# A change to a kernel

A Trainium2 kernel in Tile for eight cores. Each change is traced through the code before it is run; then its result is given, and at the end why.

## The inputs

From the reference program:

~~~python
D_MODEL = 1024
BATCH = 1
SEQ = 128
DEPTH = 1
DEC_BATCH = 1
DEC_SEQ = 512
PAST_LEN = 128
GRID_W = 64
HEAD_DIM = 64
N_HEADS = D_MODEL // 128
N_KV_HEADS = N_HEADS // 4
KV_GROUP = N_HEADS // N_KV_HEADS
ATTN_CH = N_HEADS * HEAD_DIM
KV_CH = N_KV_HEADS * HEAD_DIM
CONV_CH = D_MODEL // 2
CONV_WIDTH = 31
POOL_WINDOWS = (2, 4, 8, 16)
POOL_GROUPS = 4
POOL_CH = D_MODEL // 2
POOL_GROUP_CH = POOL_CH // POOL_GROUPS
FOURIER_HEADS = 4
FOURIER_CH = D_MODEL // 2
FOURIER_HEAD_CH = FOURIER_CH // FOURIER_HEADS
MIX_WIDTH = ATTN_CH + CONV_CH + POOL_CH + FOURIER_CH
IN_COLS = ATTN_CH + 2 * KV_CH + 2 * CONV_CH + POOL_CH + FOURIER_CH
N_EXPERT_GROUPS = 4
EXPERTS_PER_GROUP = 4
N_EXPERTS = N_EXPERT_GROUPS * EXPERTS_PER_GROUP
TOP_K_IN_GROUP = 2
EXPERT_FF = D_MODEL // 4
ROPE_THETA = 10000.0
ROPE_PAIRS_PER_AXIS = HEAD_DIM // 4
Q_BLOCK = 128
EPS = 1e-6
N_MOD = 6
kernel_name = 'hybrid_flow_prefix_trunk_step'
~~~

The reference program's inputs, by name, type and shape, before any split over the cores:

~~~text
x_prompt: bfloat16 [1, 128, 1024]
x_sample: bfloat16 [1, 512, 1024]
cache_k: bfloat16 [1, 1, 128, 2, 64]
cache_v: bfloat16 [1, 1, 128, 2, 64]
c: bfloat16 [1, 1024]
c_ctx: bfloat16 [1024]
w_ada: bfloat16 [1, 1024, 6144]
b_ada: bfloat16 [1, 6144]
norm_mix: bfloat16 [1, 1024]
norm_ffn: bfloat16 [1, 1024]
w_in: bfloat16 [1, 1024, 2816]
w_out: bfloat16 [1, 2048, 1024]
q_norm: bfloat16 [1, 64]
k_norm: bfloat16 [1, 64]
conv_w: bfloat16 [1, 31, 512]
conv_b: bfloat16 [1, 512]
conv_ln_g: bfloat16 [1, 512]
conv_ln_b: bfloat16 [1, 512]
pool_w: bfloat16 [1, 4, 128, 128]
pool_scale: bfloat16 [1, 512]
router_group_w: bfloat16 [1, 1024, 4]
router_group_b: bfloat16 [1, 4]
router_expert_w: bfloat16 [1, 1024, 16]
router_expert_b: bfloat16 [1, 16]
moe_w_gate: bfloat16 [1, 16, 1024, 256]
moe_w_up: bfloat16 [1, 16, 1024, 256]
moe_w_down: bfloat16 [1, 16, 256, 1024]
final_norm: bfloat16 [1024]
~~~

## The kernel

This version passes the check below. Parts that the changes do not touch are left out, as marked.

~~~python
import numpy as np
import ml_dtypes
from concourse import mybir, bass
from concourse.libnrt import get_dma_mask_from_physical
from concourse.replica_groups import PhysicalAddress, logical_to_physical_core_id
BF = mybir.dt.bfloat16
F32 = mybir.dt.float32
F16 = mybir.dt.float16
I32 = mybir.dt.int32
AF = mybir.ActivationFunctionType
OP = mybir.AluOpType
AX = mybir.AxisListType
G8 = [list(range(8))]
U32 = mybir.dt.uint32
ET = mybir.EngineType
CAP = 24
def input_shard_spec():
    return {}
def _dbg(nc, name, ap, dt=None):
    pass
def _tables():
    t = {}
    t["identf"] = np.eye(128, dtype=np.float32)
    row = np.repeat(np.arange(8), 64).astype(np.float32)
    col = np.tile(np.arange(64), 8).astype(np.float32)
# ... lines 26 to 30 left out
    M = np.zeros((8, 128, 4352), np.float32)
    N = np.zeros((8, 128, 256), np.float32)
    F = np.zeros((8, 128, 4), np.float32)
    def dft(n):
        a = (np.outer(np.arange(n), np.arange(n)) % n) * (2 * np.pi / n)
        return np.cos(a), np.sin(a)
    for c in range(8):
        m1, m2 = {}, {}
        for L in (128, 512):
# ... lines 40 to 47 left out
            else:
                C, S = dft(L)
# ... lines 50 to 54 left out
        if c >= 4:
            C, S = dft(128)
# ... lines 57 to 69 left out
def kernel(tc, ins, outs):
    nc = tc.nc
    V, A, P, T, D = nc.vector, nc.scalar, nc.gpsimd, nc.tensor, nc.sync
# ... lines 73 to 80 left out
    with tc.sbuf_pool(name="sb", bufs=1) as sb, tc.psum_pool(name="ps", bufs=1) as psp, \
            tc.manual_schedule(engines={ET.PE, ET.Activation, ET.DVE, ET.Pool, ET.SP}):
        ctr = [0]
        def til(shape, dt, name, bufs=1, tag=None):
            return sb.tile(shape, dt, name=name, tag=tag or name, bufs=bufs)
        def ps(tag, dt=F32):
            ctr[0] += 1
            n = 1024 if tag[0] == "A" else 512
            return psp.tile([128, n if dt == F32 else 2 * n], dt, name=f"{tag}_{ctr[0]}", tag=tag, bufs=1)
        def mm(out, l, r, st, sp):
            T.matmul(out, lhsT=l, rhs=r, start=st, stop=sp)
        def tt(out, a, b, op, e=None):
            (e or V).tensor_tensor(out=out, in0=a, in1=b, op=op)
        def stt(out, a, s, b, o0, o1):
            V.scalar_tensor_tensor(out=out, in0=a, scalar=s, in1=b, op0=o0, op1=o1)
        def ts(out, a, s1, s2, o0, o1, e=None):
            (e or V).tensor_scalar(out=out, in0=a, scalar1=s1, scalar2=s2, op0=o0, op1=o1)
        def act(out, a, f, **k):
            A.activation(out=out, in_=a, func=f, **k)
        def cp(out, a, e=None):
            (e or V).tensor_copy(out=out, in_=a)
        def red(out, a, op=OP.add, **k):
            V.tensor_reduce(out=out, in_=a, axis=AX.X, op=op, **k)
        def rsqrt(y, v, a, between=()):
            between = list(between)
            def gap():
                if between:
                    between.pop(0)()
# ... lines 109 to 113 left out
            for _ in range(2):
                tt(a, y, y, OP.mult)
                gap()
                stt(a, a, -0.5, v, OP.mult, OP.mult)
                gap()
                stt(y, a, 1.5, y, OP.add, OP.mult)
                gap()
            while between:
                gap()
        def rsqrt_p(y, v):
            P.tensor_tensor(out=y, in0=v, in1=nhalf[0:y.shape[0], 0:y.shape[1]], op=OP.pow)
        class Exchange:
            def __init__(self, *o, sems=1):
                self.o, self.inc = o, 0
                self.block = tc.collective(replica_groups=G8, shared_outs=list(o), sems=sems)
                self.cc = self.block.__enter__()
            def send(self, i, kind, pat, n=0):
                self.inc += self.cc.remote_dma_broadcast_einops(self.o[n], i, remote_sem=self.cc.sems[0], **{kind: pat})
            def wait(self):
                self.cc.wait_inc(self.cc.sems[0], self.inc, acquire=list(self.o))
                self.block.__exit__(None, None, None)
        def fill(bank, n, cols=512):
            w = ps(bank)
            for _ in range(n):
                mm(w[:, 0:cols], warm[:, 0:128], warm[:, 128:128 + cols], True, True)
        f2 = lambda ap: ap.rearrange("p a b -> p (a b)")
        f3 = lambda ap: ap.rearrange("p a b c -> p (a b c)")
        rows = lambda ap, n=128: ap.rearrange("(a b) -> a b", b=n)
        mod1 = til([128, 8, 4], F32, "mod1e")
        x_mod1 = Exchange(mod1[:])
        cnd = til([16, 128], BF, "cnd")
        D.dma_start(out=cnd[0:8, :], in_=rows(ins["c_ctx"][:]))
        A.dma_start(out=cnd[8:16, :], in_=rows(ins["c"][0, :]))
        idb = til([128, 128], BF, "idb")
        A.dma_start(out=idb[:], in_=c_idf[:])
        prm1 = til([64, 128], BF, "prm1")
        P.dma_start(out=prm1[0:8, :], in_=rows(ins["norm_mix"][0]))
        P.dma_start(out=prm1[16:64, :], in_=rows(ins["b_ada"][0]))
        P.dma_start(out=prm1[8:16, :], in_=rows(ins["norm_ffn"][0]))
        w_ada = ins["w_ada"][0].rearrange("(k p) c -> p k c", p=128)
        xt = til([128, 5, 1024], BF, "xt")
        def load_x(i):
            D.dma_start(out=xt[:, i], in_=ins["x_sample"][0, 128 * i - 128:128 * i, :] if i else ins["x_prompt"][0])
        wa1 = til([128, 8, 256], BF, "wa1")
        D.dma_start(out=wa1[:], in_=w_ada[:, :, bass.ds(pid * 256, 256)])
# ... lines 159 to 161 left out
        V.memset(warm[:], 0.0)
        wps = ps("A0")
        for _ in range(7):
            mm(wps[:, 0:512], warm[:, 0:128], warm[:, 128:640], True, True)
        dmy = til([128, 1], F32, "dmy")
        act(dmy[:], warm[:, 0:1], AF.Tanh)
        pc = ps("b0", BF)
        T.transpose(pc[:, 0:16], cnd[:], idb[0:16, 0:16])
        fill("A0", 2)
        sil = til([128, 16], F32, "sil")
        th = til([128, 16], F32, "sil_t")
        cT = til([128, 16], F32, "cT")
        act(th[:], pc[:, 0:16], AF.Tanh, scale=0.5)
        ts(cT[:], pc[:, 0:16], 0.5, 0.0, OP.mult, OP.add)
        stt(sil[:], th[:], 1.0, cT[:], OP.add, OP.mult)
        prm2 = til([64, 128], BF, "prm2")
        P.memset(prm2[:], 0.0)
        qkw = til([128, 2, 64], BF, "qkw")
        rtab = til([80, 384], F32, "rtab")
        A.dma_start(out=prm2[16:17, 0:64], in_=ins["conv_b"][0:1, bass.ds(pid * 64, 64)])
        A.dma_start(out=prm2[17:48, 0:64], in_=ins["conv_w"][0, :, bass.ds(pid * 64, 64)])
        A.dma_start(out=prm2[49:57, :], in_=rows(ins["final_norm"][:]))
        A.dma_start(out=prm2[0:8, 64:128], in_=rows(ins["conv_ln_g"][0], 64))
        A.dma_start(out=prm2[8:16, 64:128], in_=rows(ins["conv_ln_b"][0], 64))
        A.dma_start(out=prm2[48:49, :], in_=ins["pool_scale"][0:1, bass.ds((pid % 4) * 128, 128)])
        crhs = til([128, 8, 2, 2], BF, "crhs")
        silk = sil[:].rearrange("p (c k) -> p k c", c=2)
        cp(crhs[:, :, 0, :], silk)
        tt(crhs[:, :, 1, :], silk, crhs[:, :, 0, :], OP.subtract)
        idh = til([128, 128], F16, "idh")
        cp(idh[:], idb[:])
        idk = til([128, 64], BF, "idk")
        tt(idk[:], idb[:, 0:64], idb[:, 64:128], OP.add)
        def modmm(w, nb, name, bank):
            pm = ps(bank)
            for b in range(nb):
                for k in range(8):
                    mm(pm[:, 4 * b:4 * b + 4], w[:, k, b * 128:b * 128 + 128], f2(crhs[:, k]), k == 0, k == 7)
            mine = til([128, nb * 2], F32, name + "m")
            red(mine[:].rearrange("p (b c) -> p b c", c=2), pm[:, 0:4 * nb].rearrange("p (b h c) -> p b c h", h=2, c=2))
            return mine
        mod1m = modmm(wa1, 2, "mod1", "b1")
# ... lines 204 to 206 left out
        D.dma_start(out=wqkv[:, :, 0:64], in_=win[:, :, bass.ds(pid * 64, 64)])
        D.dma_start(out=wqkv[:, :, 64:128], in_=win[:, :, bass.ds((pid // 4) * 64 + 512, 64)])
        D.dma_start(out=wqkv[:, :, 128:192], in_=win[:, :, bass.ds((pid // 4) * 64 + 640, 64)])
# ... lines 210 to 212 left out
        D.dma_start(out=rope[:].rearrange("p a b c -> p (a b c)"), in_=c_rope[:])
        wagp = til([128, 8, 256], BF, "wagp")
        wag, wpf = wagp[:, :, 0:128], wagp[:, :, 128:256]
        D.dma_start(out=wagp[:, :, 0:64], in_=win[:, :, bass.ds(pid * 64 + 768, 64)])
        D.dma_start(out=wagp[:, :, 64:128], in_=win[:, :, bass.ds(pid * 64 + 1280, 64)])
        load_x(0)
        D.dma_start(out=wpf, in_=win[:, :, bass.ds(pid * 128 + 1792, 128)])
        ckv = til([128, 2, 64], BF, "ckv")
        D.dma_start(out=ckv[:, 0], in_=ins["cache_k"][0, 0, :, bass.ds(pid // 4, 1), :].rearrange("t o d -> t (o d)"))
        D.dma_start(out=ckv[:, 1], in_=ins["cache_v"][0, 0, :, bass.ds(pid // 4, 1), :].rearrange("t o d -> t (o d)"))
        pw = til([128, 128], BF, "pw")
        D.dma_start(out=pw[:], in_=ins["pool_w"][0, bass.ds(pid % 4, 1)].rearrange("o p c -> p (o c)"))
        Nt = til([128, 256], F16, "Nt")
        D.dma_start(out=Nt[:], in_=c_N[bass.ds(pid, 1)].rearrange("o p c -> p (o c)"))
        Ft = til([128, 4], F32, "Ft")
        D.dma_start(out=Ft[:], in_=c_F[bass.ds(pid, 1)].rearrange("o p c -> p (o c)"))
        wa2 = til([128, 8, 512], BF, "wa2")
        D.dma_start(out=wa2[:], in_=w_ada[:, :, bass.ds(pid * 512 + 2048, 512)])
        Mt = til([128, 4352], F16, "Mt")
        D.dma_start(out=Mt[:], in_=c_M[bass.ds(pid, 1)].rearrange("o p c -> p (o c)"))
        wout = ins["w_out"][0]
        wop = til([128, 8, 1024], BF, "wop")
        woa = til([128, 8, 1024], BF, "woa")
        for j in range(2):
            D.dma_start(out=wop[:, 4 * j:4 * j + 4], in_=wout[1024 + 512 * j:1536 + 512 * j, :].rearrange("(k p) c -> p k c", p=128))
        xown = til([80, 1024], BF, "xown")
        D.dma_start(out=xown[0:16, :], in_=ins["x_prompt"][0, bass.ds(pid * 16, 16), :])
        D.dma_start(out=xown[16:80, :], in_=ins["x_sample"][0, bass.ds(pid * 64, 64), :])
        rw = til([128, 8, 20], BF, "rw")
        D.dma_start(out=rw[:, :, 0:4], in_=ins["router_group_w"][0].rearrange("(k p) c -> p k c", p=128))
        D.dma_start(out=rw[:, :, 4:20], in_=ins["router_expert_w"][0].rearrange("(k p) c -> p k c", p=128))
        D.dma_start(out=rtab[:, 0:128], in_=c_rt[:, 0:128])
        rbias = til([80, 20], BF, "rbias")
        D.dma_start(out=rbias[:, 0:4], in_=ins["router_group_b"][0].partition_broadcast(80))
        D.dma_start(out=rbias[:, 4:20], in_=ins["router_expert_b"][0].partition_broadcast(80))
        for j in range(2):
            for g in range(2):
                D.dma_start(out=woa[64 * g:64 * g + 64, 4 * j:4 * j + 4],
                            in_=wout[512 * g + 256 * j:512 * g + 256 * j + 256, :].rearrange("(k p) c -> p k c", p=64))
        nhalf = til([128, 10], F32, "nhalf")
        P.memset(nhalf[:], -0.5)
        v1 = til([128, 5, 65], F16, "v1")
        vc = til([128, 65], BF, "vc")
        kBT = til([65, 768], F16, "kBT")
        u2 = til([128, 2, 344], BF, "u2")
        wpad = til([128, 36], F32, "wpad")
        NM = til([128, 5, 65], F16, "NM")
        ones = til([128, 128], BF, "ones")
        o512 = til([128, 128], BF, "o512")
        P.memset(ones[:], 1.0)
        P.memset(o512[:], 1.0 / 512)
        P.memset(wpad[:], 0.0)
        P.memset(v1[:], 1.0)
        P.memset(vc[:], 1.0)
        P.memset(kBT[0:64, 640:768], 0.0)
        P.memset(kBT[64:65, :], 1.0)
        P.memset(u2[:], 0.0)
        P.memset(NM[:], 0.0)
        x_mod1.send(mod1m[:], "repeat", "R p f -> S p R f")
        x_mod1.wait()
        mod2 = til([128, 8, 8], F32, "mod2e")
        x_mod2 = Exchange(mod2[:])
        P.dma_start(out=qkw[:, 0], in_=ins["q_norm"][0].partition_broadcast(128))
        P.dma_start(out=qkw[:, 1], in_=ins["k_norm"][0].partition_broadcast(128))
        P.dma_start(out=rtab[0:4, 128:384], in_=c_rt[0:4, 128:384])
        xT = til([128, 8, 640], BF, "xT")
        ss = til([128, 5], F32, "ss")
        rst = til([128, 5], F32, "rst")
        def square_act(i):
            act(til([128, 1024], BF, "junk")[:], xt[:, i], AF.Square, accum_out=ss[:, i:i + 1])
        def square_dve(i):
            jk = til([128, 1024], BF, "junk2")
            V.scalar_tensor_tensor(out=jk[:], in0=xt[:, i], scalar=1.0, in1=xt[:, i], op0=OP.mult, op1=OP.mult, accum_out=ss[:, i:i + 1])
        def x_transpose(i, pt, eng):
            for k in range(8):
                T.transpose(pt[:, k * 128:k * 128 + 128], xt[:, i, k * 128:k * 128 + 128], idb[:])
            src = pt.rearrange("p (a b) -> p a b", a=8)
            o = xT[:, :, i * 128:i * 128 + 128]
            if eng == "A":
                A.copy(out=o, in_=src)
            else:
                cp(o, src)
        prT = til([128, 128], F32, "prT")
        x_transpose(1, ps("b2", BF)[:], "V")
        pp = ps("b0", BF)
        T.transpose(pp[:, 0:64], prm1[:], idb[0:64, 0:64])
        cp(prT[:, 0:64], pp[:, 0:64])
        px2 = ps("b3", BF)
        for k in range(8):
            T.transpose(px2[:, k * 128:k * 128 + 128], xt[:, 2, k * 128:k * 128 + 128], idb[:])
        bT = prT[:, 16:64].rearrange("p (s k) -> p s k", k=8)
        md1 = til([128, 2, 8, 2], F32, "md1")
        m1v = mod1[:].rearrange("p r (b c) -> p (r b) c", c=2).rearrange("p (s k) c -> p s k c", s=2)
        tt(md1[:], m1v, bT[:, 0:2, :].unsqueeze(3).to_broadcast([128, 2, 8, 2]), OP.add)
        stt(md1[:, 1], md1[:, 1], 1.0, prT[:, 0:8].unsqueeze(2).to_broadcast([128, 8, 2]), OP.add, OP.mult)
        _dbg(nc, "md1", md1[:].rearrange("p a b c -> p (a b c)"))
        shr = til([128, 8, 2, 2], BF, "shr")
        cp(shr[:, :, 0], md1[:, 0])
        tt(shr[:, :, 1], md1[:, 0], shr[:, :, 0], OP.subtract)
        cp(xT[:, :, 256:384], px2[:].rearrange("p (a b) -> p a b", a=8))
        pgr = ps("A0")
        for i in (1, 2):
            xi = lambda k: xT[:, k, i * 128:i * 128 + 128]
            for k in range(8):
                mm(pgr[:, 512 * i - 512:512 * i - 384], xi(k), xi(k), k == 0, k == 7)
        for i in (1, 2):
            jk = til([128, 128], F32, "jk")
            V.scalar_tensor_tensor(out=jk[:], in0=pgr[:, 512 * i - 512:512 * i - 384], scalar=1.0, in1=idb[:], op0=OP.mult, op1=OP.mult,
                                   accum_out=ss[:, i:i + 1])
        wap = til([128, 8, 2, 256], BF, "wap", tag="hh")
        wqx = til([128, 8, 2, 320], BF, "wqx", tag="hl")
        xp = wqx[:, :, :, 192:320]
        def job(kind, k):
            if kind == "q":
                return [wqx[:, k, s, 0:192] for s in range(2)], wqkv[:, k]
            r = {"a": slice(0, 128), "p": slice(128, 256), "ap": slice(0, 256)}[kind]
            return [wap[:, k, s, r] for s in range(2)], wagp[:, k, r]
        def hi(kind, k, e="A"):
            o, src = job(kind, k)
            a = md1[:, 1, k, 1:2]
            if e == "A":
                act(o[0], src, AF.Copy, scale=a)
            else:
                ts(o[0], src, a, 0.0, OP.mult, OP.add, e=P if e == "P" else None)
        def lo(kind, k):
            o, src = job(kind, k)
            stt(o[1], src, md1[:, 1, k, 1:2], o[0], OP.mult, OP.subtract)
        qkv = til([128, 5, 192], F32, "qkv")
        r4 = til([4, 192], F32, "r4")
# ... lines 342 to 345 left out
        for kk in range(8):
            mm(prw[0:4, 0:192], f2(shr[:, kk]), wqkv[:, kk], kk == 0, kk == 7)
        hi("q", 0, "V")
        lo("q", 0)
        for k in range(1, 8):
            hi("q", k)
            lo("q", k)
        pa0 = ps("A0")
        pq = [None, pa0[:, 0:512], pa0[:, 512:1024], ps("b2")[:], ps("b3")[:]]
        def qkv_mm(i, k):
            for s in range(2):
                if i:
                    mm(pq[i][:, 0:192], xT[:, k, i * 128:i * 128 + 128], wqx[:, k, s, 0:192], k == 0 and s == 0, k == 7 and s == 1)
                else:
                    mm(pq[0][:, 0:192], xp[:, k, s], wqkv[:, k], k == 0 and s == 0, k == 7 and s == 1)
        def x_evac(i, pt, eng):
            (A.copy if eng == "A" else V.tensor_copy)(out=xT[:, :, i * 128:i * 128 + 128], in_=pt.rearrange("p (a b) -> p a b", a=8))
        def x_tr(i, pt):
            for k in range(8):
                T.transpose(pt[:, k * 128:k * 128 + 128], xt[:, i, k * 128:k * 128 + 128], idb[:])
        px3, px4 = ps("A1", BF)[:, 0:1024], ps("b0", BF)[:]
        for k in range(8):
            qkv_mm(1, k)
# ... lines 369 to 375 left out
        A.copy(out=r4[:], in_=prw[0:4, 0:192])
# ... lines 377 to 380 left out
        cp(qkwf[:], qkw[:], P)
        ts(qkwf[:, 0], qkwf[:, 0], 0.125, 0.0, OP.mult, OP.add, e=P)
        qkws = til([128, 2, 64], F32, "qkws")
        ev = lambda ap: ap.rearrange("p a (d two) -> p a d two", two=2)
        ts(ev(qkws[:])[:, :, :, 0], ev(qkwf[:])[:, :, :, 1], -1.0, 0.0, OP.mult, OP.add, e=P)
        cp(ev(qkws[:])[:, :, :, 1], ev(qkwf[:])[:, :, :, 0], P)
        cg = til([128, 4, 2, 64], F32, "cg")
# ... lines 388 to 393 left out
        px0 = ps("A1", BF)[:, 0:1024]
# ... lines 395 to 398 left out
        p2 = ps("b0", BF)
# ... lines 400 to 406 left out
        A.copy(out=xp[:, :, 0], in_=xp32[:])
        square_act(0)
        A.copy(out=f2(shq[:]), in_=psq[:, 0:384])
# ... lines 410 to 423 left out
        def mk_wc(p):
            tt(Wc[:, :, p], idk[:].unsqueeze(1).to_broadcast([128, 17, 64]),
               wpad[:, 1 - p:1 - p + 34].rearrange("q (m two) -> q m two", two=2)[:, :, 0:1].to_broadcast([128, 17, 64]), OP.mult, e=P)
        TS = ((1, 0, 512), (0, 512, 640))
        def proj_s(po_, o, ks):
            for k in ks:
                for s in range(2):
                    mm(po_[:, 0:512], wap[:, k, s, o:o + 128], xT[:, k, 128:640], k == 0 and s == 0, k == 7 and s == 1)
        def proj_p(po_, w):
            for k in range(8):
                for s in range(2):
                    mm(po_[:, 512:640], w[:, k], xp[:, k, s], k == 0 and s == 0, k == 7 and s == 1)
# ... lines 436 to 444 left out
        pag = ps("A1")
        proj_s(pag, 0, range(4))
        pq[0] = ps("b0")[:]
# ... lines 448 to 458 left out
        A.copy(out=v1[:, :, 0:64], in_=qkv[:, :, 128:192])
        def t2_half(j, i, e=None):
            tt(qe(t2[:, i:i + 1], j), qe(qk4[:, 1 + i:2 + i], 1 - j), qe(sg[:, i:i + 1], j), OP.mult, e=e)
# ... lines 462 to 473 left out
        KC = til([128, 2, 64], BF, "KC")
# ... lines 475 to 477 left out
        pkc = ps("A0", BF)
        T.transpose(pkc[:, 0:128], f2(KC[:]), idb[:])
        A.copy(out=kcT[:], in_=pkc[:, 0:128])
        mod2m = modmm(wa2, 4, "mod2", "b1")
        prs, prs0 = ps("b2"), ps("b0")
# ... lines 483 to 486 left out
        A.copy(out=rsb[:, 0:512], in_=prs[:])
        A.copy(out=rsb[:, 512:640], in_=prs0[:, 0:128])
        psh_ = ps("b3")
# ... lines 490 to 495 left out
        pps = ps("b2")
# ... lines 497 to 501 left out
        QA = til([128, 5, 2, 64], F16, "QA")
        KA = til([128, 5, 2, 64], F16, "KA")
        KB = til([128, 5, 64], F16, "KB")
        cp(QA[:, :, 0], qf[:, :, 0])
        A.copy(out=KA[:, :, 0], in_=qf[:, :, 1])
        A.copy(out=KA[:, :, 1], in_=qf[:, :, 1])
        tt(QA[:, :, 1], qf[:, :, 0], QA[:, :, 0], OP.subtract)
        tt(KB[:], qf[:, :, 1], KA[:, :, 0], OP.subtract)
        tg = til([64, 640], F32, "tg")
# ... lines 511 to 516 left out
        mk_wc(1)
        x_mod2.wait()
        mixr = til([128, 8, 2, 80], BF, "mixr")
        mixc = til([128, 8, 2, 80], BF, "mixc")
# ... lines 521 to 525 left out
        bx = til([128, 4, 8, 80], F32, "bx")
# ... lines 527 to 531 left out
        def mk_bx(s):
            cp(bx[:, s, :, 0:16], md2[:, s, :, 0:1].to_broadcast([128, 8, 16]), P)
            cp(bx[:, s, :, 16:80], md2[:, s, :, 1:2].to_broadcast([128, 8, 64]), P)
        qT = til([128, 640], F16, "qT")
        kT = til([128, 640], F16, "kT")
        qm = til([65, 640], F16, "qm")
        pqt = ps("b0", F16)
# ... lines 539 to 543 left out
        pkb = ps("b3", F16)
        for i in range(5):
            T.transpose(pkb[0:64, i * 128:i * 128 + 128], KB[:, i], idh[:])
        A.copy(out=qT[:], in_=pqt[:, 0:640])
# ... lines 548 to 550 left out
        def row_max(i, bank):
            pm_ = ps(bank)
            l = qT[0:64, i * 128:i * 128 + 128]
            if i == 0:
                mm(pm_[:, 0:128], l, kT[0:64, 0:128], True, True)
                red(nm[:, 0:1], pm_[:, 0:128], OP.max, negate=True)
            else:
                mm(pm_[:, 0:512], l, kT[0:64, 128:640], True, True)
                mm(pm_[:, 512:640], l, kcT[0:64, :], True, True)
                red(nm[:, i:i + 1], pm_[:, 0:640], OP.max, negate=True)
# ... lines 561 to 570 left out
        A.copy(out=qm[0:64, :], in_=pqt[0:64, 0:640])
        A.copy(out=kBT[0:64, 0:640], in_=pkb[0:64, 0:640])
# ... lines 573 to 593 left out
        pcv = ps("b3")
        def conv_mm(m0, m1):
            for m in range(m0, m1):
                for s in range(2):
                    mm(pcv[:, 0:328], f2(Wc[:, m]), u2[:, s, m:m + 328], m == 0 and s == 0, m == 16 and s == 1)
        pnm = ps("b0", F16)
# ... lines 600 to 607 left out
        def score(kt, o):
            if kt < 4:
                l1, l2 = kT[:, 128 + kt * 128:256 + kt * 128], kBT[:, 128 + kt * 128:256 + kt * 128]
            else:
                l1, l2 = kcT[:], kBT[:, 640:768]
            mm(o, l1, qT[:, 128:640], True, False)
            mm(o, l2, qm[:, 128:640], False, True)
        for q in range(2):
            p_ = ps(("A0", "A1")[q])
# ... lines 617 to 649 left out
        x_conv.send(pht_(csend, slice(64, 128)), "rearrange", "R p S f -> S p R f")
        x_conv.wait()
        mixp = til([128, 8, 2, 80], BF, "mixp")
        x_attn = Exchange(pht_(mixr, slice(0, 64)), pht_(mixp, slice(0, 128)))
        VA = til([128, 5, 128], F16, "VA")
        VB = til([128, 5, 128], F16, "VB")
        pv2 = ps("A0")
# ... lines 657 to 674 left out
        po = ps("b2")
# ... lines 676 to 687 left out
        psh = ps("A1")
        for k in range(8):
            mm(psh[0:80, k * 128:k * 128 + 128], sh2[:, 0, k], idb[:], True, True)
        plr = ps("b3")
# ... lines 692 to 694 left out
        A.copy(out=sht[:], in_=psh[0:80, :])
        po4 = po[:, 0:325].rearrange("p (i d) -> p i d", d=65)
        rec = til([128, 5], F32, "rec")
        V.reciprocal(out=rec[:], in_=po4[:, :, 64])
# ... lines 699 to 701 left out
        OA = til([128, 5, 2, 64], BF, "OA")
# ... lines 703 to 715 left out
        pot = ps("b0", BF)
# ... lines 717 to 719 left out
        def as_cp(h, e):
            r = slice(64 * h, 64 * h + 64)
            for o, a, b in ((16, 128, 640), (0, 0, 128)):
                src = pot[r, a:b].rearrange("p (s i) -> p s i", s=8)
                (A.copy if e == "A" else V.tensor_copy)(out=asend[:, :, h, o:o + (b - a) // 8], in_=src)
        def ps_lo(j):
            stt(pfs[j][1][:, :, 1], pfs[j][0], psc[:], pfs[j][1][:, :, 0], OP.mult, OP.subtract)
# ... lines 727 to 736 left out
        pst = ps("b3")
# ... lines 738 to 743 left out
        A.copy(out=xo[:].rearrange("p k t -> p (k t)"), in_=pxo[:, 0:640])
# ... lines 745 to 748 left out
        x_attn.send(pht_(psend, slice(0, 128)), "rearrange", "R p S f -> S p R f", 1)
        x_attn.wait()
        kvr = til([128, 8, 128], BF, "kvr", tag="junk2")
        x_kv = Exchange(kvr[:])
        x_kv.send(kvo[:], "repeat", "R p f -> S p R f")
        x_kv.wait()
        mk_bx(3)
        _dbg(nc, "mixp", mixp[:].rearrange("p r h t -> p (r h t)"), BF)
# ... lines 757 to 767 left out
        pst2 = ps("b3")
# ... lines 769 to 773 left out
        for r in range(2):
            rr = slice(4 * r, 4 * r + 4)
            tt(yv[cv, rr], yv[cv, rr], cr[cv].unsqueeze(1).to_broadcast([64, 4, 80]), OP.mult)
            for q in range(4 * r, 4 * r + 4):
                if q % 2:
                    act(yv[cv, q], yv[cv, q], AF.Identity, scale=prh[cv, q:q + 1], bias=prh[cv, 8 + q:9 + q])
                else:
                    ts(yv[cv, q], yv[cv, q], prh[cv, q:q + 1], prh[cv, 8 + q:9 + q], OP.mult, OP.add)
            act(yt[cv, rr], yv[cv, rr], AF.Tanh)
        for r in range(2):
            rr = slice(4 * r, 4 * r + 4)
            stt(yv[cv, rr], yt[cv, rr], 1.0, yv[cv, rr], OP.add, OP.mult)
            act(mixr[cv, rr, 0], yv[cv, rr], AF.Copy)
            tt(mixr[cv, rr, 1], yv[cv, rr], mixr[cv, rr, 0], OP.subtract)
        _dbg(nc, "conv", yv[cv].rearrange("p r t -> p (r t)"))
        x1 = til([128, 8, 80], F32, "x1", tag="uc")
        xf = til([128, 8, 80], F32, "xf", tag="sq")
        xh = til([128, 2, 8, 80], BF, "xh", tag="sg")
        sq1 = til([128, 8, 80], BF, "sq1", tag="QA")
        kb2 = [ps("A0"), ps("A1")]
        kb = [ps(b)[:, 0:80] for b in ("b0", "b1", "b2", "b3")] + [t_[:, 512 * j:512 * j + 80] for t_ in kb2 for j in range(2)]
        rh = [(r, h) for r in range(8) for h in range(2)]
        for k in range(8):
            for r, h in rh:
                mm(kb[k], wop[:, r, k * 128:k * 128 + 128], mixp[:, r, h], r == 0 and h == 0, False)
        rou = {}
        def router_k(k):
            if not rou:
                rou["pht"] = [ps("b0"), ps("b1")]
                rou["pss"], rou["pr"] = ps("b2"), ps("b3")
            mm(rou["pss"][0:80, 0:1], sq1[:, k], ones[:, 0:1], k == 0, k == 7)
            for s in range(2):
                mm(rou["pr"][0:80, 0:20], xh[:, s, k], rw[:, k], k == 0 and s == 0, k == 7 and s == 1)
            mm(rou["pht"][k // 4][0:80, (k % 4) * 128:(k % 4) * 128 + 128], xh[:, 0, k], idb[:], True, True)
        def x1_lo(kk):
            tt(xh[:, 1, kk], xf[:, kk], xh[:, 0, kk], OP.subtract)
        def x1_part(kk, prev):
            if kk.start == 4:
                tt(x1[:, kk], kb2[0][:].rearrange("p (b q) -> p b q", b=2)[:, :, 0:80], bx[:, 0, kk], OP.mult)
            else:
                for k in range(kk.start, kk.stop):
                    tt(x1[:, k], kb[k], bx[:, 0, k], OP.mult)
            if prev:
                x1_lo(prev)
            tt(x1[:, kk], x1[:, kk], xo[:, kk], OP.add)
            tt(xf[:, kk], x1[:, kk], bx[:, 2, kk], OP.mult)
            act(xh[:, 0, kk], xf[:, kk], AF.Copy)
            act(sq1[:, kk], x1[:, kk], AF.Square)
        prev = None
        for kk in (slice(0, 2), slice(2, 4), slice(4, 6), slice(6, 7), slice(7, 8)):
            for k in range(kk.start, kk.stop):
                for r, h in rh:
                    mm(kb[k], woa[:, r, k * 128:k * 128 + 128], mixr[:, r, h], False, r == 7 and h == 1)
            x1_part(kk, prev)
            prev = kk
# ... lines 829 to 833 left out
        router_k(7)
        _dbg(nc, "x1", x1[:].rearrange("p r t -> p (r t)"))
        pht, pss, pr = rou["pht"], rou["pss"], rou["pr"]
        fill("A1", 9)
        NQ, QC = 4, 256
        yall = til([80, NQ, 8, QC], BF, "yall", tag="wop")
        P.memset(yall[:].rearrange("p q r c -> p (q r c)"), 0.0)
        v2 = til([80, 1], F32, "v2")
        r2 = til([80, 1], F32, "r2")
# ... lines 843 to 850 left out
        V.memset(e8[:], -3.0e38)
        ts(v2[:], pss[0:80, 0:1], 1.0 / 1024, 1e-6, OP.mult, OP.add)
        rsqrt_p(r2[:], v2[:])
        stt(g8[:, 0:4], pr[0:80, 0:4], r2[:, 0:1], lsh[:, 0:4], OP.mult, OP.add)
        stt(le[:], pr[0:80, 4:20], r2[:, 0:1], lsh[:, 4:20], OP.mult, OP.add)
        hft = til([80, 1024], BF, "hft", tag="wagp")
        def mk_hft(q):
            c = slice(128 * q, 128 * q + 128)
            stt(hft[:, c], pht[q // 4][0:80, 128 * (q % 4):128 * (q % 4) + 128], r2[:, 0:1], sht[:, c], OP.mult, OP.add)
        V.max(out=gm[:], in_=g8[:])
        V.max_index(out=gi[:], in_max=gm[:], in_values=g8[:])
        io1 = rtab[:, 80:80 + CAP]
        io0 = rtab[:, 108:112]
        ohg = til([80, 4], F32, "ohg")
        tt(ohg[:], io0, gi[:, 0:1].to_broadcast([80, 4]), OP.is_equal)
        mk_hft(0)
        e44 = til([80, 4, 4], F32, "e44")
        tt(e44[:], le[:].rearrange("p (g e) -> p g e", g=4), ohg[:].unsqueeze(2).to_broadcast([80, 4, 4]), OP.mult)
        mk_hft(1)
        red(e8[:, 0:4], e44[:].rearrange("p g e -> p e g"))
        mk_hft(2)
        V.max(out=em[:], in_=e8[:])
        mk_hft(3)
        V.max_index(out=ei[:], in_max=em[:], in_values=e8[:])
        oh2 = til([80, 2, 4], F32, "oh2")
        tt(oh2[:], io0.unsqueeze(1).to_broadcast([80, 2, 4]), ei[:, 0:2].unsqueeze(2).to_broadcast([80, 2, 4]), OP.is_equal)
        mk_hft(4)
        m4 = til([80, 4], F32, "m4")
        tt(m4[:], oh2[:, 0], oh2[:, 1], OP.add)
        g44 = lambda a: a.unsqueeze(2).to_broadcast([80, 4, 4])
        e44b = lambda a: a.unsqueeze(1).to_broadcast([80, 4, 4])
        q44 = lambda t_: t_[:].rearrange("p (g e) -> p g e", g=4)
        sel = til([80, 16], BF, "sel")
        tt(q44(sel), g44(ohg[:]), e44b(m4[:]), OP.mult)
        prk = ps("A0")
        mm(prk[0:80, 0:16], ub[:], sel[:], True, True)
        mk_hft(5)
        fill("A1", 4)
        rk = til([80, 16], F32, "rk")
        stt(rk[:], prk[0:80, 0:16], 1.0, sel[:], OP.add, OP.mult)
        Sel = til([80, 16, CAP], BF, "Sel")
        tt(Sel[:], io1.unsqueeze(1).to_broadcast([80, 16, CAP]), rk[:].unsqueeze(2).to_broadcast([80, 16, CAP]), OP.is_equal)
        for q in (6, 7):
            mk_hft(q)
        E2 = 2 * CAP
        dd = til([128, 2, 8, 8, E2], BF, "dd", tag="woa")
        dsend, drecv = dd[:, 0], dd[:, 1]
        x_disp = Exchange(drecv.rearrange("p r k m -> p r (k m)"))
        for k in range(8):
            pd = ps(("b2", "b3", "b0", "b1")[k % 4])
            mm(pd[:, 0:8 * E2], hft[:, k * 128:k * 128 + 128], f2(Sel[:]), True, True)
            src = pd[:, 0:8 * E2].rearrange("p (s m) -> p s m", s=8)
            if k % 2:
                A.copy(out=dsend[:, :, k, :], in_=src)
            else:
                cp(dsend[:, :, k, :], src)
        ngm = til([80, 1], F32, "ngm")
        nem = til([80, 1], F32, "nem")
        ts(ngm[:], gm[:, 0:1], -1.0, 0.0, OP.mult, OP.add)
        ts(nem[:], em[:, 0:1], -1.0, 0.0, OP.mult, OP.add)
        ge = til([80, 4], F32, "ge")
        gs = til([80, 1], F32, "gs")
        act(ge[:], g8[:, 0:4], AF.Exp, bias=ngm[:, 0:1], accum_out=gs[:])
        ee = til([80, 2], F32, "ee")
        es = til([80, 1], F32, "es")
        act(ee[:], em[:, 0:2], AF.Exp, bias=nem[:, 0:1], accum_out=es[:])
        ovc = til([80, 16], BF, "ovc", tag="lsh")
        ts(ovc[:], rk[:], CAP + 0.5, 0.0, OP.is_gt, OP.add)
        pov = ps("b1")
        mm(pov[0:1, 0:16], ones[0:80, 0:1], ovc[:], True, True)
        ovn = til([1, 1], F32, "ovn")
        ovi = til([1, 1], I32, "ovi")
        red(ovn[:], pov[0:1, 0:16])
        cp(ovi[:], ovn[:])
        act(dmy[0:80, :], gs[:], AF.Silu)
        x_disp.send(dsend.rearrange("p r k m -> p r (k m)"), "rearrange", "R p S f -> S p R f")
        x_disp.wait()
        yrecv = til([8 * (CAP // 2), 4, 1024], BF, "yrecv", tag="Mt")
        x_y = Exchange(f2(yrecv[:]))
        gw = til([80, 1], F32, "gw")
        V.reciprocal(out=gw[:], in_=gs[:])
        er = til([80, 1], F32, "er")
        V.reciprocal(out=er[:], in_=es[:])
        tt(er[:], er[:], gw[:], OP.mult)
        ts(ee[:], ee[:], er[:, 0:1], 0.0, OP.mult, OP.add)
        l4 = til([80, 4], F32, "l4")
        ts(l4[:], oh2[:, 0], ee[:, 0:1], 0.0, OP.mult, OP.add)
        stt(l4[:], oh2[:, 1], ee[:, 1:2], l4[:], OP.mult, OP.add)
        gates = til([80, 16], F32, "gates")
        tt(q44(gates), g44(ohg[:]), e44b(l4[:]), OP.mult)
        _dbg(nc, "gates", gates[:])
        J = CAP // 2
        SelG = til([80, 2, 2, 8, J], BF, "SelG")
        for e in range(2):
            ge_ = gates[:].rearrange("p (r e) -> p e r", e=2)[:, e].unsqueeze(2).to_broadcast([80, 8, CAP])
            tt(SelG[:, e].rearrange("p h r j -> p r h j"),
               Sel[:].rearrange("p (r e) (h j) -> p e r h j", e=2, h=2)[:, e],
               ge_.rearrange("p r (h j) -> p r h j", h=2), OP.mult)
        fill("A1", 6)
        pgt = ps("b0", BF)
        GT = til([8 * J, 4, 80], BF, "GT")
        for e in range(2):
            for h in range(2):
                q = 2 * e + h
                T.transpose(pgt[0:8 * J, 80 * q:80 * q + 80], f2(SelG[:, e, h]), idb[0:80, 0:80])
        cp(GT[:].rearrange("p q t -> p (q t)"), pgt[0:8 * J, 0:320])
        for h in range(2):
            D.dma_start(out=outs[2][0, 0, :, h, :], in_=kvr[:, 4 * h, 0:64])
            D.dma_start(out=outs[3][0, 0, :, h, :], in_=kvr[:, 4 * h, 64:128])
        go = til([80, 16], F32, "go", tag="nm_go")
        stt(go[:], rk[:], CAP + 0.5, gates[:], OP.is_gt, OP.mult)
        nov = nc.values_load(ovi[0:1, 0:1], min_val=0, max_val=1280)
        with tc.If(nov > 0):
            hTo = til([128, 8, 80], BF, "hTo", tag="cg")
            pth = ps("b0", BF)
            for k in range(8):
                T.transpose(pth[:, k * 80:k * 80 + 80], hft[:, k * 128:k * 128 + 128], idb[0:80, 0:80])
            cp(f2(hTo[:]), pth[:, 0:640])
            with tc.For_i(0, 16, 1) as ei_:
                wgu_ = til([128, 2, 8, 256], BF, "wgu_", tag="wa2")
                wd_ = til([128, 2, 1024], BF, "wd_", tag="xT")
                for g, nme in enumerate(("moe_w_gate", "moe_w_up")):
                    D.dma_start(out=wgu_[:, g], in_=ins[nme][0, bass.ds(ei_, 1)].rearrange("o (k p) f -> p (o k) f", p=128))
                D.dma_start(out=wd_[:], in_=ins["moe_w_down"][0, bass.ds(ei_, 1)].rearrange("o (k p) f -> p (o k) f", p=128))
                dgo = til([80, 80], BF, "dgo", tag="cra")
                gcol = til([80, 1], F32, "gcol")
                cp(gcol[:], go[:, bass.ds(ei_, 1)])
                ts(dgo[:], idb[0:80, 0:80], gcol[:, 0:1], 0.0, OP.mult, OP.add)
                pgb = ps("b1")
                mm(pgb[:, 0:80], ones[0:80, :], dgo[:], True, True)
                gb = til([128, 80], F32, "gb", tag="va")
                cp(gb[:], pgb[:, 0:80])
                ho = til([128, 2, 80], BF, "ho", tag="cr")
                for f in range(2):
                    pgo, puo = ps("b2"), ps("b3")
                    for g, b in ((0, pgo), (1, puo)):
                        for k in range(8):
                            mm(b[:, 0:80], wgu_[:, g, k, f * 128:f * 128 + 128], hTo[:, k], k == 0, k == 7)
                    so = til([128, 80], F32, "so", tag="m2_")
                    act(so[:], pgo[:, 0:80], AF.Silu)
                    tt(so[:], so[:], puo[:, 0:80], OP.mult)
                    tt(ho[:, f], so[:], gb[:], OP.mult)
                pdo = ps("A0")
                for k in range(8):
                    for f in range(2):
                        mm(pdo[:, k * 128:k * 128 + 80], wd_[:, f, k * 128:k * 128 + 128], ho[:, f], f == 0, f == 1)
                po_ = til([128, 8, 80], F32, "po_", tag="agf")
                tt(po_[:], pdo[:].rearrange("p (k t) -> p k t", k=8)[:, :, 0:80], bx[:, 3], OP.mult)
                tt(x1[:], x1[:], po_[:], OP.add)
        NT = 8 * CAP
        hid = til([128, 2, 2, 2, 8, J], BF, "hid")
        rhj = lambda a: a.rearrange("p (r h j) -> p r h j", r=8, h=2)
        for e in range(2):
            for f in range(2):
                pg = ps(("A0", "A1")[f])
                for g in range(2):
                    for k in range(8):
                        mm(pg[:, 512 * g:512 * g + NT], wgu[e][:, g, k, f * 128:f * 128 + 128],
                           drecv[:, :, k, e * CAP:e * CAP + CAP], k == 0, k == 7)
                sgl = til([128, NT], F32, "sgl", bufs=2)
                act(sgl[:], pg[:, 0:NT], AF.Silu)
                tt(hid[:, e, f].rearrange("p h r j -> p r h j"), rhj(sgl[:]), rhj(pg[:, 512:512 + NT]), OP.mult)
        ysend = til([8 * J, 4, 1024], BF, "ysend", tag="wa2")
        for e in range(2):
            for h in range(2):
                for c in range(2):
                    py = ps(("b0", "b1", "b2", "b3")[2 * h + c])
                    for f in range(2):
                        mm(py[0:8 * J, :], f2(hid[:, e, f, h]), wdn[:, e, f, 512 * c:512 * c + 512], f == 0, f == 1)
                    o = ysend[:, 2 * e + h, 512 * c:512 * c + 512]
                    if c == 0:
                        A.copy(out=o, in_=py[0:8 * J, :])
                    else:
                        cp(o, py[0:8 * J, :])
        x_y.send(f2(ysend[:]), "rearrange", "R (S j) c -> S (R j) c")
        x_y.wait()
        x_out = Exchange(yall[:], sems=NQ)
        x2 = til([128, 8, 80], F32, "x2", tag="tg")
        sq2 = til([128, 8, 80], BF, "sq2", tag="qT")
        yw = til([128, 8, 80], BF, "yw", tag="kT")
        fill("b0", 14)
        pcbs = [ps("A0"), ps("A1")]
        for g in range(2):
            for k4 in range(4):
                k = 4 * g + k4
                for q in range(4):
                    mm(pcbs[g][:, k4 * 80:k4 * 80 + 80], yrecv[:, q, k * 128:k * 128 + 128], GT[:, q], q == 0, q == 3)
        for g in range(2):
            r = slice(4 * g, 4 * g + 4)
            tt(x2[:, r], pcbs[g][:, 0:320].rearrange("p (k t) -> p k t", k=4), bx[:, 3, r], OP.mult)
        for g in range(2):
            r = slice(4 * g, 4 * g + 4)
            tt(x2[:, r], x2[:, r], x1[:, r], OP.add)
            act(sq2[:, r], x2[:, r], AF.Square)
        for g in range(2):
            r = slice(4 * g, 4 * g + 4)
            tt(yw[:, r], x2[:, r], prT[:, 113 + 4 * g:117 + 4 * g].unsqueeze(2).to_broadcast([128, 4, 80]), OP.mult)
        pfn = ps("b2")
        for k in range(8):
            mm(pfn[0:80, 0:1], sq2[:, k], ones[:, 0:1], k == 0, k == 7)
        pyt = ps("b3", BF)
        for k in range(8):
            T.transpose(pyt[0:80, k * 128:k * 128 + 128], yw[:, k], idb[:])
        v3 = til([80, 1], F32, "v3")
        r3 = til([80, 1], F32, "r3")
        ts(v3[:], pfn[0:80, 0:1], 1.0 / 1024, 1e-6, OP.mult, OP.add)
        rsqrt_p(r3[:], v3[:])
        yo = til([80, 1024], BF, "yo", tag="wagp")
        for q in range(NQ):
            c = slice(QC * q, QC * q + QC)
            if q == 1:
                act(yo[:, c], pyt[0:80, c], AF.Copy, scale=r3[:, 0:1])
            else:
                ts(yo[:, c], pyt[0:80, c], r3[:, 0:1], 0.0, OP.mult, OP.add)
        for arm in tc.SwitchCoreId([ET.Pool]):
            rank = arm.logical % 8
            phys = [logical_to_physical_core_id(arm.logical - rank + r, arm.node_id_4) for r in range(8)]
            masks = [get_dma_mask_from_physical(p_, phys[0]) for p_ in phys]
            root = PhysicalAddress.from_phys(phys[0], node_id=arm.node_id_4)
            for q in range(NQ):
                x_out.cc.remote_dma(yall[:, q, rank], yo[:, QC * q:QC * q + QC], remote_sem=x_out.cc.sems[q], pid=root.pnc,
                                    routing_id=root.rid, dma_engine_mask=masks[rank])
            if rank == 0:
                for q in range(NQ):
                    x_out.cc.wait_inc(x_out.cc.sems[q], sum(m.bit_count() for m in masks), acquire=[yall[:, q]])
        x_out.block.__exit__(None, None, None)
        for q in range(NQ):
            c = slice(QC * q, QC * q + QC)
            D.dma_start(out=outs[1][0].rearrange("(r p) d -> p r d", r=8)[:, :, c], in_=yall[16:80, q])
            A.dma_start(out=outs[0][0].rearrange("(r p) d -> p r d", r=8)[:, :, c], in_=yall[0:16, q])
~~~

## The check

Each version is built for the chip and then run in the instruction-level simulator with its race detector on. The run must end, and the outputs must be finite and agree with the reference within bounds. A version can fail by a data race, a semaphore race, a deadlock, NaN or inf, wrong values, a read of memory that it has not written, or a refusal by the build. The simulator fills memory that was never written with NaN and refuses most reads of bytes that still belong to an earlier tile. Tile gives a tile its slot at its first write; tiles of one tag take their slots in the order in which the code first writes them, while other ready work may be reordered; a deadlock over slots is found when the kernel is built. The race detector takes semaphore waits and drains, with what follows from them, as order. Queue order serves between TensorE's matmuls and transposes, except in the row-tile case below; on another engine it does not order a compute instruction's write after an earlier compute instruction's read, whatever the distance. It also counts as data races, when nothing orders them, two engines on one PSUM bank and 32-partition quadrant, reads included; two matmuls from different row tiles of one tiling mode into one bank and quadrant; and two Pool instructions in which different Q7 cores both read or both write the same 16 partitions, the cores being counted from each operand's start partition. A wait on an engine's compute instruction covers its earlier compute instructions. Most reads of SBUF or PSUM bytes last written under another tensor's name are refused, padding included.

## Change 1, to the kernel above

~~~diff
--- before.py
+++ after.py
@@ -249,6 +249,8 @@
             for g in range(2):
                 D.dma_start(out=woa[64 * g:64 * g + 64, 4 * j:4 * j + 4],
                             in_=wout[512 * g + 256 * j:512 * g + 256 * j + 256, :].rearrange("(k p) c -> p k c", p=64))
+        fnr = til([80, 1024], BF, "fnr")
+        D.dma_start(out=fnr[:], in_=ins["final_norm"][:].partition_broadcast(80))
         nhalf = til([128, 10], F32, "nhalf")
         P.memset(nhalf[:], -0.5)
         v1 = til([128, 5, 65], F16, "v1")
@@ -916,6 +918,7 @@
         act(ee[:], em[:, 0:2], AF.Exp, bias=nem[:, 0:1], accum_out=es[:])
         ovc = til([80, 16], BF, "ovc", tag="lsh")
         ts(ovc[:], rk[:], CAP + 0.5, 0.0, OP.is_gt, OP.add)
+        fill("A1", 2)
         pov = ps("b1")
         mm(pov[0:1, 0:16], ones[0:80, 0:1], ovc[:], True, True)
         ovn = til([1, 1], F32, "ovn")
@@ -923,10 +926,9 @@
         red(ovn[:], pov[0:1, 0:16])
         cp(ovi[:], ovn[:])
         act(dmy[0:80, :], gs[:], AF.Silu)
+        fill("A1", 10)
         x_disp.send(dsend.rearrange("p r k m -> p r (k m)"), "rearrange", "R p S f -> S p R f")
-        x_disp.wait()
-        yrecv = til([8 * (CAP // 2), 4, 1024], BF, "yrecv", tag="Mt")
-        x_y = Exchange(f2(yrecv[:]))
+        nov = nc.values_load(ovi[0:1, 0:1], min_val=0, max_val=1280)
         gw = til([80, 1], F32, "gw")
         V.reciprocal(out=gw[:], in_=gs[:])
         er = til([80, 1], F32, "er")
@@ -939,28 +941,9 @@
         gates = til([80, 16], F32, "gates")
         tt(q44(gates), g44(ohg[:]), e44b(l4[:]), OP.mult)
         _dbg(nc, "gates", gates[:])
-        J = CAP // 2
-        SelG = til([80, 2, 2, 8, J], BF, "SelG")
-        for e in range(2):
-            ge_ = gates[:].rearrange("p (r e) -> p e r", e=2)[:, e].unsqueeze(2).to_broadcast([80, 8, CAP])
-            tt(SelG[:, e].rearrange("p h r j -> p r h j"),
-               Sel[:].rearrange("p (r e) (h j) -> p e r h j", e=2, h=2)[:, e],
-               ge_.rearrange("p r (h j) -> p r h j", h=2), OP.mult)
-        fill("A1", 6)
-        pgt = ps("b0", BF)
-        GT = til([8 * J, 4, 80], BF, "GT")
-        for e in range(2):
-            for h in range(2):
-                q = 2 * e + h
-                T.transpose(pgt[0:8 * J, 80 * q:80 * q + 80], f2(SelG[:, e, h]), idb[0:80, 0:80])
-        cp(GT[:].rearrange("p q t -> p (q t)"), pgt[0:8 * J, 0:320])
-        for h in range(2):
-            D.dma_start(out=outs[2][0, 0, :, h, :], in_=kvr[:, 4 * h, 0:64])
-            D.dma_start(out=outs[3][0, 0, :, h, :], in_=kvr[:, 4 * h, 64:128])
-        go = til([80, 16], F32, "go", tag="nm_go")
-        stt(go[:], rk[:], CAP + 0.5, gates[:], OP.is_gt, OP.mult)
-        nov = nc.values_load(ovi[0:1, 0:1], min_val=0, max_val=1280)
         with tc.If(nov > 0):
+            go = til([80, 16], F32, "go", tag="nm_go")
+            stt(go[:], rk[:], CAP + 0.5, gates[:], OP.is_gt, OP.mult)
             hTo = til([128, 8, 80], BF, "hTo", tag="cg")
             pth = ps("b0", BF)
             for k in range(8):
@@ -997,10 +980,32 @@
                 po_ = til([128, 8, 80], F32, "po_", tag="agf")
                 tt(po_[:], pdo[:].rearrange("p (k t) -> p k t", k=8)[:, :, 0:80], bx[:, 3], OP.mult)
                 tt(x1[:], x1[:], po_[:], OP.add)
+        x_disp.wait()
+        yrecv = til([8 * (CAP // 2), 4, 1024], BF, "yrecv", tag="Mt")
+        x_y = Exchange(f2(yrecv[:]))
+        J = CAP // 2
+        SelG = til([80, 2, 2, 8, J], BF, "SelG")
+        for e in range(2):
+            ge_ = gates[:].rearrange("p (r e) -> p e r", e=2)[:, e].unsqueeze(2).to_broadcast([80, 8, CAP])
+            tt(SelG[:, e].rearrange("p h r j -> p r h j"),
+               Sel[:].rearrange("p (r e) (h j) -> p e r h j", e=2, h=2)[:, e],
+               ge_.rearrange("p r (h j) -> p r h j", h=2), OP.mult)
+        fill("A1", 4)
+        x1s = [til([128, 8, 80], BF, f"x1s{i}", tag=t) for i, t in enumerate(("qT", "kT"))]
+        P.tensor_copy(out=x1s[0][:], in_=x1[:])
+        tt(x1s[1][:], x1[:], x1s[0][:], OP.subtract, P)
         NT = 8 * CAP
         hid = til([128, 2, 2, 2, 8, J], BF, "hid")
         rhj = lambda a: a.rearrange("p (r h j) -> p r h j", r=8, h=2)
         for e in range(2):
+            if e == 1:
+                pgt = ps("b0", BF)
+                GT = til([8 * J, 4, 80], BF, "GT")
+                for e in range(2):
+                    for h in range(2):
+                        q = 2 * e + h
+                        T.transpose(pgt[0:8 * J, 80 * q:80 * q + 80], f2(SelG[:, e, h]), idb[0:80, 0:80])
+                cp(GT[:].rearrange("p q t -> p (q t)"), pgt[0:8 * J, 0:320])
             for f in range(2):
                 pg = ps(("A0", "A1")[f])
                 for g in range(2):
@@ -1010,6 +1015,9 @@
                 sgl = til([128, NT], F32, "sgl", bufs=2)
                 act(sgl[:], pg[:, 0:NT], AF.Silu)
                 tt(hid[:, e, f].rearrange("p h r j -> p r h j"), rhj(sgl[:]), rhj(pg[:, 512:512 + NT]), OP.mult)
+        for h in range(2):
+            D.dma_start(out=outs[2][0, 0, :, h, :], in_=kvr[:, 4 * h, 0:64])
+            D.dma_start(out=outs[3][0, 0, :, h, :], in_=kvr[:, 4 * h, 64:128])
         ysend = til([8 * J, 4, 1024], BF, "ysend", tag="wa2")
         for e in range(2):
             for h in range(2):
@@ -1025,43 +1033,38 @@
         x_y.send(f2(ysend[:]), "rearrange", "R (S j) c -> S (R j) c")
         x_y.wait()
         x_out = Exchange(yall[:], sems=NQ)
-        x2 = til([128, 8, 80], F32, "x2", tag="tg")
-        sq2 = til([128, 8, 80], BF, "sq2", tag="qT")
-        yw = til([128, 8, 80], BF, "yw", tag="kT")
-        fill("b0", 14)
+        m2 = til([128, 8, 80], BF, "m2", tag="tg")
+        pyt = [ps("b2"), ps("b3")]
+        for k in range(8):
+            for i in range(2):
+                mm(pyt[k // 4][0:80, (k % 4) * 128:(k % 4) * 128 + 128], x1s[i][:, k], idb[:], i == 0, False)
+        fill("b0", 8)
         pcbs = [ps("A0"), ps("A1")]
-        for g in range(2):
-            for k4 in range(4):
-                k = 4 * g + k4
-                for q in range(4):
-                    mm(pcbs[g][:, k4 * 80:k4 * 80 + 80], yrecv[:, q, k * 128:k * 128 + 128], GT[:, q], q == 0, q == 3)
-        for g in range(2):
-            r = slice(4 * g, 4 * g + 4)
-            tt(x2[:, r], pcbs[g][:, 0:320].rearrange("p (k t) -> p k t", k=4), bx[:, 3, r], OP.mult)
-        for g in range(2):
-            r = slice(4 * g, 4 * g + 4)
-            tt(x2[:, r], x2[:, r], x1[:, r], OP.add)
-            act(sq2[:, r], x2[:, r], AF.Square)
-        for g in range(2):
-            r = slice(4 * g, 4 * g + 4)
-            tt(yw[:, r], x2[:, r], prT[:, 113 + 4 * g:117 + 4 * g].unsqueeze(2).to_broadcast([128, 4, 80]), OP.mult)
-        pfn = ps("b2")
-        for k in range(8):
-            mm(pfn[0:80, 0:1], sq2[:, k], ones[:, 0:1], k == 0, k == 7)
-        pyt = ps("b3", BF)
-        for k in range(8):
-            T.transpose(pyt[0:80, k * 128:k * 128 + 128], yw[:, k], idb[:])
+        for k in range(8):
+            for q in range(4):
+                mm(pcbs[k // 4][:, 512 * (k // 2 % 2) + k % 2 * 80:512 * (k // 2 % 2) + k % 2 * 80 + 80],
+                   yrecv[:, q, k * 128:k * 128 + 128], GT[:, q], q == 0, q == 3)
+        jk = til([80, 4, 256], BF, "jk", tag="junk")
+        ss2 = til([80, 4], F32, "ss2")
+        for h in range(4):
+            k2 = slice(2 * h, 2 * h + 2)
+            tt(m2[:, k2], pcbs[h // 2][:, 512 * (h % 2):512 * (h % 2) + 160].rearrange("p (k t) -> p k t", k=2), bx[:, 3, k2], OP.mult)
+            for k in (2 * h, 2 * h + 1):
+                mm(pyt[k // 4][0:80, (k % 4) * 128:(k % 4) * 128 + 128], m2[:, k], idb[:], False, True)
+            x2 = pyt[h // 2][0:80, 256 * (h % 2):256 * (h % 2) + 256]
+            if h < 3:
+                act(jk[:, h], x2, AF.Square, accum_out=ss2[:, h:h + 1])
+            else:
+                V.scalar_tensor_tensor(out=jk[:, h], in0=x2, scalar=1.0, in1=x2, op0=OP.mult, op1=OP.mult, accum_out=ss2[:, h:h + 1])
         v3 = til([80, 1], F32, "v3")
         r3 = til([80, 1], F32, "r3")
-        ts(v3[:], pfn[0:80, 0:1], 1.0 / 1024, 1e-6, OP.mult, OP.add)
+        red(v3[:], ss2[:])
+        ts(v3[:], v3[:], 1.0 / 1024, 1e-6, OP.mult, OP.add)
         rsqrt_p(r3[:], v3[:])
         yo = til([80, 1024], BF, "yo", tag="wagp")
         for q in range(NQ):
             c = slice(QC * q, QC * q + QC)
-            if q == 1:
-                act(yo[:, c], pyt[0:80, c], AF.Copy, scale=r3[:, 0:1])
-            else:
-                ts(yo[:, c], pyt[0:80, c], r3[:, 0:1], 0.0, OP.mult, OP.add)
+            stt(yo[:, c], pyt[q // 2][0:80, 256 * (q % 2):256 * (q % 2) + 256], r3[:, 0:1], fnr[:, c], OP.mult, OP.mult)
         for arm in tc.SwitchCoreId([ET.Pool]):
             rank = arm.logical % 8
             phys = [logical_to_physical_core_id(arm.logical - rank + r, arm.node_id_4) for r in range(8)]
~~~

### Trace

1. Inventory of the hunks, in order.
- `fnr`: new [80,1024] BF tile (2048 bytes per partition), filled by one `D.dma_start` with `partition_broadcast(80)`.
- `fill("A1", 2)` and `fill("A1", 10)`: more warm-up matmuls in bank pair A1.
- `nov` load and the `tc.If` move ahead of `x_disp.wait()`; `go` (tag "nm_go") moves inside the If.
- `x_disp.wait()`, `yrecv` (tag "Mt"), the `x_y` Exchange and `SelG` move below the If.
- New `x1s[0]`, `x1s[1]` (tags "qT", "kT"), written on Pool from `x1`.
- `pgt`/`GT` move into the `e == 1` trip of the hidden-layer loop; the cache output DMAs move after that loop.
- Final part: `m2` (tag "tg"), F32 `pyt` pair in b2 and b3, `pcbs` spread over four banks, `jk` (tag "junk"), `ss2`, and a new norm ending with `fnr`.

2. `fnr`. Is it written before it is read? The DMA writes all [80,1024] under that name early; the only reader is the last `stt(yo[:, c], ..., fnr[:, c], ...)`, and Tile makes that wait. It is a plain BF-to-BF load from SP, like `rbias`. The total of SBUF cannot be formed from the printed lines; the growth is about 2 KiB, so space stays a small residue.

3. The If before `x_disp.wait()`. Does it read anything that the exchange delivers? Its body uses `go`, `hft`, `hTo`, `bx`, `x1`, `gates` and weights, never `drecv`. `gates` is completed by `tt(q44(gates), g44(ohg[:]), e44b(l4[:]), OP.mult)` ahead of the If, and `ovi` by `cp(ovi[:], ovn[:])` ahead of the load. The wait on the receive remains ahead of the first `drecv` read in the `e` loop. The If formerly sat between opening and closing `x_y`; now it sits between opening and closing `x_disp`. `x_disp.send` has been issued before it, so no peer is held by a skipped send: every core sends whatever its `nov` is. Nothing here forms a cycle.

4. `go` inside the If. Is it read outside? Its only reader is `cp(gcol[:], go[:, bass.ds(ei_, 1)])`, in that body. This closes.

5. `x1s`. Pool copies `x1` to BF, then subtracts: `tt(x1s[1][:], x1[:], x1s[0][:], OP.subtract, P)`. Both are SBUF operands, 128 partitions from 0, so each Q7 core reads what the same core wrote. Tags "qT" and "kT" hold 640 F16 = 1280 bytes; 8*80 BF = 1280 bytes. `x1` is updated in the If before this, so the overflow contribution is included.

6. The reused name `e`. In the outer loop, at `e == 1`, the inner `for e in range(2)` ends with `e = 1`, the value the trip needs. `wgu[e]` and `hid[:, e, f]` then use 1. `pgt` writes 4 blocks of 80 columns in b0, and `cp(GT...)` covers them; `SelG` was written before the loop. `GT` is on hand before the combine matmuls.

7. `pcbs`. Where do the groups fall? k=0: A0 column 0; k=1: 80; k=2: 512; k=3: 592; k=4..7 the same in A1. Each group of four `q` ends before the next begins in that bank, so a later start clears bits nobody needs again. Each `h` reads 160 columns of one bank, k=2h and 2h+1. `bx[:, 3, k2]` matches [128,2,80]. This closes.

8. `pyt`, first writes. The lines are `for k in range(8): for i in range(2): mm(pyt[k // 4][0:80, (k % 4) * 128:(k % 4) * 128 + 128], x1s[i][:, k], idb[:], i == 0, False)`. The intent is to leave x1 transposed in PSUM and later add `m2` with `mm(..., m2[:, k], idb[:], False, True)`. `pyt[0]` is F32 [128,512], one 2 KiB bank, holding four groups k=0..3. Do four groups open at once in one bank survive? By the Trainium skill's page on PSUM, a starting matmul clears the written bits of the whole 2 KiB bank in the quadrants that it writes, not just of its own columns, leaving the data.
- k=0, i=0: clears b2 on partitions 0-95, writes columns 0-127, sets their bits. i=1: adds the low part.
- k=1, i=0: start again in b2; the bits of columns 0-127 are cleared, columns 128-255 written and set.
- k=2: clears 128-255, sets 256-383.
- k=3: clears 256-383, sets 384-511.
- k=4..7 repeat this in b3.
At the end only columns 384-511 of each bank have set bits. The data of the others is still x1, but marked unwritten.

9. Does anything set those bits again before the later adds? `fill("b0", 8)` is another bank; `pcbs` are A0 and A1. No matmul touches b2 or b3 in between. Then h=0, k=0: `mm(pyt[0][0:80, 0:128], m2[:, 0], idb[:], False, True)` finds clear bits and overwrites. x1 is lost there. The same happens for k=1, 2, 4, 5 and 6; for k=3 and k=7 the bits are set and the sum is right. So six of eight 128-column blocks hold only the expert term, without the residual x1. This is the same on every schedule, since TensorE keeps program order. The values are finite.

10. Contrast with the start at x1: there `kb` puts each open group in its own bank (`b0`..`b3`, and halves at 512 of A0 and A1), so those late `False` matmuls do add. The new code has no such separation.

11. The square sums. h=0, 1, 2 use ScalarE `Square` with one PSUM input and `accum_out=ss2[:, h:h + 1]`. h=3 uses `V.scalar_tensor_tensor(out=jk[:, h], in0=x2, scalar=1.0, in1=x2, ...)`, with `x2 = pyt[1][0:80, 256:512]`. Both tensor inputs lie in PSUM. The Trainium skill states that VectorE may take at most one tensor input from PSUM, and that a second is read as zeros with no error reported. `ss2[:, 3]` would then be 0 and `r3` too large. The skill names no refusal by the builder; one that refuses this form would stop the version earlier. If the simulator reads both, this line does no harm, but step 9 stands.

12. Bank sharing in that loop. PE writes k=2, 3 into b2 while ScalarE reads columns 0-255 of b2 for h=0. Both touch one PSUM tile, and Tile serializes two engines on the same bank of a tensor. The same goes for h=2 and h=3 in b3. This costs time only.

13. The rest of the tail. `jk` is 4*256 BF = 2048 bytes in tag "junk", of equal size. `red(v3[:], ss2[:])` sums four written columns into F32. Each `yo` quarter reads one PSUM input, `r3` and `fnr`; indices 256*(q%2) in `pyt[q // 2]` are right. The output exchange is unchanged.

14. Weighing. Control flow, exchanges, tags and ordering close. The certain fault is in `pyt`: starts of later groups clear the bits of earlier ones, and the closing matmuls overwrite x1 in three quarters of the columns. The norm then rescales rows built mostly from the expert term, so the first output is far from the reference. The two-PSUM-input instruction also points to wrong values, or, if the builder checks for it, to a refusal. The forecast is a finite but wrong result, with a refusal as the second possibility.

Verdict before the run: it gives wrong values (chance of passing: 4 in 100).

### Result

The version was refused by the build.

~~~text
AssertionError: scalar_tensor_tensor: in0 and in1 cannot both be in PSUM; an instruction reads at most one non-scalar input from PSUM (copy one to SBUF first)
~~~

## Why change 1 failed

Another version passed the same check. Against the failing version (the hunks that bear on the fault; 3 others are left out):

~~~diff
--- before.py
+++ after.py
@@ -1034,37 +1033,38 @@
         x_y.wait()
         x_out = Exchange(yall[:], sems=NQ)
         m2 = til([128, 8, 80], BF, "m2", tag="tg")
-        pyt = [ps("b2"), ps("b3")]
+        pyt = [ps(f"b{h}") for h in range(4)]
         for k in range(8):
             for i in range(2):
-                mm(pyt[k // 4][0:80, (k % 4) * 128:(k % 4) * 128 + 128], x1s[i][:, k], idb[:], i == 0, False)
-        fill("b0", 8)
+                mm(pyt[k // 2][0:80, k % 2 * 128:k % 2 * 128 + 128], x1s[i][:, k], idb[:], i == 0 and k % 2 == 0, False)
+        fill("A0", 8)
         pcbs = [ps("A0"), ps("A1")]
         for k in range(8):
             for q in range(4):
                 mm(pcbs[k // 4][:, 512 * (k // 2 % 2) + k % 2 * 80:512 * (k // 2 % 2) + k % 2 * 80 + 80],
                    yrecv[:, q, k * 128:k * 128 + 128], GT[:, q], q == 0, q == 3)
         jk = til([80, 4, 256], BF, "jk", tag="junk")
-        ss2 = til([80, 4], F32, "ss2")
+        ss2 = til([80, 5], F32, "ss2")
+        V.memset(ss2[:, 4:5], 1e-6)
         for h in range(4):
             k2 = slice(2 * h, 2 * h + 2)
             tt(m2[:, k2], pcbs[h // 2][:, 512 * (h % 2):512 * (h % 2) + 160].rearrange("p (k t) -> p k t", k=2), bx[:, 3, k2], OP.mult)
             for k in (2 * h, 2 * h + 1):
-                mm(pyt[k // 4][0:80, (k % 4) * 128:(k % 4) * 128 + 128], m2[:, k], idb[:], False, True)
-            x2 = pyt[h // 2][0:80, 256 * (h % 2):256 * (h % 2) + 256]
-            if h < 3:
-                act(jk[:, h], x2, AF.Square, accum_out=ss2[:, h:h + 1])
-            else:
-                V.scalar_tensor_tensor(out=jk[:, h], in0=x2, scalar=1.0, in1=x2, op0=OP.mult, op1=OP.mult, accum_out=ss2[:, h:h + 1])
+                mm(pyt[h][0:80, k % 2 * 128:k % 2 * 128 + 128], m2[:, k], idb[:], False, k % 2 == 1)
+            x2 = pyt[h][0:80, 0:256]
+            if h != 1:
+                act(jk[:, h], x2, AF.Square, scale=1.0 / 32, accum_out=ss2[:, h:h + 1])
+        x2c = til([80, 256], F32, "x2c")
+        cp(x2c[:], pyt[1][0:80, 0:256])
+        V.scalar_tensor_tensor(out=jk[:, 1], in0=x2c[:], scalar=1.0 / 1024, in1=x2c[:], op0=OP.mult, op1=OP.mult, accum_out=ss2[:, 1:2])
         v3 = til([80, 1], F32, "v3")
         r3 = til([80, 1], F32, "r3")
         red(v3[:], ss2[:])
-        ts(v3[:], v3[:], 1.0 / 1024, 1e-6, OP.mult, OP.add)
         rsqrt_p(r3[:], v3[:])
         yo = til([80, 1024], BF, "yo", tag="wagp")
         for q in range(NQ):
             c = slice(QC * q, QC * q + QC)
-            stt(yo[:, c], pyt[q // 2][0:80, 256 * (q % 2):256 * (q % 2) + 256], r3[:, 0:1], fnr[:, c], OP.mult, OP.mult)
+            stt(yo[:, c], pyt[q][0:80, 0:256], r3[:, 0:1], fnr[:, c], OP.mult, OP.mult)
         for arm in tc.SwitchCoreId([ET.Pool]):
             rank = arm.logical % 8
             phys = [logical_to_physical_core_id(arm.logical - rank + r, arm.node_id_4) for r in range(8)]
~~~

The refused line is the `else` arm taken at `h == 3`: `V.scalar_tensor_tensor(out=jk[:, h], in0=x2, scalar=1.0, in1=x2, ...)`, with `x2 = pyt[h // 2][0:80, 256 * (h % 2):256 * (h % 2) + 256]`. There `x2` is `pyt[1][0:80, 256:512]`, and `pyt = [ps("b2"), ps("b3")]` are PSUM tiles, so both tensor inputs lie in PSUM. Naming the same slice twice does not make it one input. The assertion stops the build while the instruction is being made, before any value exists.

The deciding rule stands in the message and in the Trainium skill's PSUM page: at most one tensor input from PSUM per VectorE instruction. The passing kernel kept to it: its `jk` square-sum reads `in0=pgr[...]` from PSUM with `in1=idb[:]` in SBUF, and its squares of `x1` and `x2` ran on ScalarE, with one tensor input.

The repair copies first, `cp(x2c[:], pyt[1][0:80, 0:256])`, then squares `x2c[:]`, with both inputs in SBUF. That quarter is now `h == 1`; the other three, `h == 3` among them, are on `AF.Square`. That cures the fault, since each VectorE instruction now reads one PSUM tensor at most.

On a chip. The build refuses this version, so no program exists and nothing reaches a chip.

The trace in hindsight. Step 11 quoted the deciding line and rule, but then said "The skill names no refusal by the builder" and left the refusal as a mere possibility. Step 14 then put wrong values first and refusal second. An operand rule that a printed line plainly breaks can be enforced when the instruction is built, ahead of any arithmetic; both `x2` operands were visible as slices of `ps("b3")`. The ranking was wrong.

Steps 8 and 9 named a second fault: each `i == 0` start clears the written bits of its bank, so the later `m2` matmuls overwrite x1 in six of eight blocks. By the PSUM page that reasoning holds; it was not run. The passing version lacks it: four banks hold two blocks each, and `i == 0 and k % 2 == 0` starts once per bank.

Step 14 also spoke of "the first output" alone; `yo` feeds both `outs[0]` and `outs[1]`.

To carry over. When a change moves a square-sum onto a VectorE two-tensor instruction, check which memory each tensor input comes from, counting the same PSUM slice twice as two. Rank a broken operand rule that the build may check ahead of wrong values that need a run.
